# A change to a kernel

A Trainium2 kernel in raw Bass. Each change is traced through the code before it is run; then its result is given, and at the end why.

## The inputs

From the reference program:

~~~python
D_MODEL = 1024
BATCH = 1
SEQ = 256
DEPTH = 2
DEC_BATCH = 1
DEC_SEQ = 256
PAST_LEN = 128
RET_HEADS = 4
RET_HEAD_DIM = 128
RET_WIDTH = RET_HEADS * RET_HEAD_DIM
DIFF_HEADS = 4
DIFF_HEAD_DIM = 64
DIFF_V_DIM = 2 * DIFF_HEAD_DIM
DIFF_WIDTH = DIFF_HEADS * DIFF_V_DIM
MIX_WIDTH = RET_WIDTH + DIFF_WIDTH
IN_COLS = 4 * RET_WIDTH + 3 * DIFF_WIDTH
D_FF = 2816
CHUNK = 128
Q_BLOCK = 128
REL_BUCKETS = 32
REL_MAX_DIST = 128
ROPE_BASE = 10000.0
EPS = 1e-6
kernel_name = "hybrid_retention_diffattn_macaron_encoder"
_drawn_inputs = setup_inputs
def setup_inputs(seed: int = 0) -> dict:
    key = jax.random.key(seed)
    ks = jax.random.split(key, 24)
    f32 = jnp.float32
    nrm = lambda k, s, sc: jax.random.normal(k, s, f32) * sc
    gain = lambda k, s: 1.0 + 0.02 * jax.random.normal(k, s, f32)
    gamma = 1.0 - 2.0 ** (-5.0 - np.arange(RET_HEADS, dtype=np.float32))
    base_logit = jnp.asarray(np.log(gamma / (1.0 - gamma)), f32)
    decay_logit = jnp.broadcast_to(base_logit, (DEPTH, 2, RET_HEADS)) + 0.01 * jax.random.normal(ks[8], (DEPTH, 2, RET_HEADS), f32)
    return {
        "x_prompt": jax.random.normal(ks[0], (BATCH, SEQ, D_MODEL), f32),
        "x_sample": jax.random.normal(ks[1], (DEC_BATCH, DEC_SEQ, D_MODEL), f32),
        "ffn1_norm": gain(ks[2], (DEPTH, D_MODEL)),
        "ffn1_wg": nrm(ks[3], (DEPTH, D_MODEL, D_FF), D_MODEL ** -0.5),
        "ffn1_wu": nrm(ks[4], (DEPTH, D_MODEL, D_FF), D_MODEL ** -0.5),
        "ffn1_wd": nrm(ks[5], (DEPTH, D_FF, D_MODEL), D_FF ** -0.5),
        "mix_norm": gain(ks[6], (DEPTH, D_MODEL)),
        "w_in": nrm(ks[7], (DEPTH, D_MODEL, IN_COLS), D_MODEL ** -0.5),
        "ret_decay_logit": decay_logit,
        "ret_gn_g": gain(ks[9], (DEPTH, RET_WIDTH)),
        "diff_qn_g": gain(ks[10], (DEPTH, 2, DIFF_HEAD_DIM)),
        "diff_kn_g": gain(ks[11], (DEPTH, 2, DIFF_HEAD_DIM)),
        "diff_lambda": nrm(ks[12], (DEPTH, 4, DIFF_HEAD_DIM), 0.1),
        "diff_subln_g": gain(ks[13], (DEPTH, DIFF_V_DIM)),
        "rel_bias_table": nrm(ks[14], (REL_BUCKETS, DIFF_HEADS), 0.1),
        "w_out": nrm(ks[15], (DEPTH, MIX_WIDTH, D_MODEL), MIX_WIDTH ** -0.5),
        "ffn2_norm": gain(ks[16], (DEPTH, D_MODEL)),
        "ffn2_wg": nrm(ks[17], (DEPTH, D_MODEL, D_FF), D_MODEL ** -0.5),
        "ffn2_wu": nrm(ks[18], (DEPTH, D_MODEL, D_FF), D_MODEL ** -0.5),
        "ffn2_wd": nrm(ks[19], (DEPTH, D_FF, D_MODEL), D_FF ** -0.5),
        "final_norm": gain(ks[20], (DEPTH, D_MODEL)),
    }
def setup_inputs(seed=0):
    import zlib
    import numpy as np
    out = dict(_drawn_inputs(seed))
    spreads = {}
    factors = {'ffn1_norm': 3.123,
     'ret_gn_g': 5.029,
     'diff_qn_g': 4.049,
     'diff_kn_g': 4.202,
     'diff_subln_g': 3.411,
     'ffn2_norm': 5.377}
    for name, (base, spread) in spreads.items():
        noise = np.random.default_rng([zlib.crc32(name.encode()), seed]).standard_normal(out[name].shape)
        drawn = base * np.exp(spread * noise) if base else spread * noise
        out[name] = __import__('jax').numpy.asarray(drawn.astype(out[name].dtype))
    for name, factor in factors.items():
        out[name] = (out[name] * factor).astype(out[name].dtype)
    return out
~~~

## The kernel

This version passes the check below. Parts that the changes do not touch are left out, as marked.

~~~python
import math
from contextlib import ExitStack
import numpy as np
import concourse.bass as bass
from concourse import mybir
F32 = mybir.dt.float32
F32R = mybir.dt.float32r
ALU = mybir.AluOpType
ACT = mybir.ActivationFunctionType
AX = mybir.AxisListType
P = 128
DEPTH = 2
SEQ = 256
BATCHES = 2
T = SEQ * BATCHES
# ... lines 16 to 18 left out
NF = D_FF // P
# ... lines 20 to 27 left out
UT = 8
SLOTS = 4
RAW = 2
AHEAD = SLOTS
PROJ_TILES = 28
CLASSIC = 2
FAST = NF - CLASSIC
KH = KD // 2
PLAIN_AT = 8
SPACER = 64
W_AT = (0, UT * P, 2 * UT * P, 3 * UT * P + SPACER)
W_PART = SLOTS * UT * P + SPACER
X_PART = 2 * UT * P
GAP = 56
PAIRED = 2
JS = UT // 2
E_DOWN = 2 * CLASSIC
E_ATT = E_DOWN + KD
E_OUT = E_ATT + PROJ_TILES
E_FFN2 = E_OUT + KD
E_FFN = (0, E_FFN2)
UNITS = E_FFN2 + E_ATT
DOWN_SLOT = (0, 1, 2, 3, 4, 5, 3, 4)
LAST_DOWN_SLOT = (0, 1, 2, 3, 4, 5, 0, 1)
WHOLE = KD // 2
HALVED = KD - WHOLE
FAST_SLOTS = ((0, 1, 2), (3, 4, 5))
CLASSIC_SLOT = (0, 1, 2, 5)
BLOCKS = []
for _c in range(len(CHUNKS)):
    BLOCKS += [("t", _c, _i) for _i in range(0 if _c else CLASSIC, CHUNKS[_c])]
    if _c < PAIRED:
        BLOCKS += [("d", _c, _q) for _q in range(KD // 2)]
NB = len(BLOCKS)
def index(f, b):
# ... lines 63 to 68 stand in the diff
    return E_FFN[f] + E_DOWN + k
RAW_AT, TILES_OF = {}, []
for _f in range(2):
    for _e in range(2 * CLASSIC):
        RAW_AT["e", E_FFN[_f] + _e] = _e % 2
    TILES_OF += [UT] * (2 * CLASSIC)
    for _b in range(NB):
        for _w in range(2):
            RAW_AT["t", index(_f, _b), _w] = 2 * (1 - _b % 2) + _w
    for _k in range(KD):
        RAW_AT["e", down_unit(_f, _k)] = 2 * (1 - _k // 2 % 2) + _k % 2
    TILES_OF += [CHUNKS[-1]] * KD
    if _f == 0:
        for _e in range(PROJ_TILES + KD):
            RAW_AT["e", E_ATT + _e] = _e % 2
        TILES_OF += [UT] * (PROJ_TILES + KD)
assert len(TILES_OF) == UNITS
RAW_LOADS = [sum(r == s for r in RAW_AT.values()) for s in range(2 * RAW)]
RAW_NTH, RAW_BEFORE, _last = {}, {}, {}
for _turn in range(2):
    _count = [0] * (2 * RAW)
    for _key, _r in RAW_AT.items():
        RAW_NTH[_key] = _count[_r]
        RAW_BEFORE[_turn, _key] = _last.get(_r)
        _last[_r] = (_turn, _key)
        _count[_r] += 1
TILES = ([("rg", h) for h in range(HEADS)] + [(k, h) for h in range(HEADS) for k in ("dk", "dq", "dv")]
         + [(k, h) for h in range(HEADS) for k in ("rk", "rq", "rv")])
COLUMN = {"rq": 0, "rk": 4, "rv": 8, "rg": 12, "dq": 16, "dk": 20, "dv": 24}
MIX_ORDER = [("d", 0), ("d", 1), ("d", 2), ("r", 0), ("d", 3), ("r", 1), ("r", 2), ("r", 3)]
STEPS = 31
N_ITEMS = HEADS * BATCHES
SOFTS = 3
def scores_at(n): return 7 + 3 * (n // 2) + n % 2
def turn_at(n): return scores_at(n) + 3
# ... lines 104 to 141 left out
BIAS_BLOCKS = [BLOCKS.index(_b) for _b in (("d", 0, 0), ("d", 0, 3), ("d", 1, 3))]
def build(nc, x, w_gu, w_dn, w_p, w_o, par, lam_vec, table, one_hot, cossin, rel, ident_in, centre_in, y):
    with ExitStack() as ctx:
# ... lines 145 to 179 left out
        with ExitStack() as ffn_only:
# ... lines 181 to 187 left out
            p1_copy = sb_ffn("p1_copy", [P, SEQ])
            u2 = sb_ffn("u2", [P, SEQ])
# ... lines 190 to 226 left out
        first_p6 = odd_out[:, 0:SEQ]
        prod = {1: banks[0][:, 0:SEQ], 2: banks[1][:, 0:SEQ], 6: banks[1][:, SEQ:T], 5: banks[4][:, 0:SEQ],
# ... lines 229 to 247 left out
        def at(signal_, l, n):
            count = per_layer[id(signal_)]
            return l * count + n if count else n
# ... lines 251 to 295 left out
        gate_ready = signal("gate_ready", 2 * NF)
        up_ready = signal("up_ready", 2 * CLASSIC)
        p_done = {q: signal(f"p{q}_done", 2 * NB) for q in range(1, 8)}
        g_hi = signal("g_hi", 2 * NB)
        g_lo = signal("g_lo", 2 * NB)
        t1_done = signal("t1_done", 2 * NB)
        t13_done = signal("t13_done", 2 * NB)
        t13_hi = signal("t13_hi", 2 * NB)
        t13_lo = signal("t13_lo", 2 * NB)
        b22_hi = signal("b22_hi", 2 * NB)
        b22_lo = signal("b22_lo", 2 * NB)
        t1_copied = signal("t1_copied", 2 * NB)
        t2_done = signal("t2_done", 2 * NB)
        t4_done = signal("t4_done", 2 * NB)
        x_hi = signal("x_hi", 4 * NB)
        x_lo = signal("x_lo", 4 * NB)
        p1_copied = signal("p1_copied", 2 * NB)
        c11_done = signal("c11_done", 2 * NB)
        u2_done = signal("u2_done", 2 * NB)
        u43_done = signal("u43_done", 2 * NB)
        c21_done = signal("c21_done", 2 * NB)
        c22_done = signal("c22_done", 2 * NB)
        c12_done = signal("c12_done", 2 * NB)
# ... lines 319 to 351 left out
        max_ready = signal("max_ready", N_ITEMS)
        exp_done = signal("exp_done", N_ITEMS)
        soft_ready = signal("soft_ready", N_ITEMS)
        mixv_done = signal("mixv_done", N_ITEMS)
        o_d_ready = signal("o_d_ready", HEADS)
        o_d_sq = signal("o_d_sq", HEADS)
        sub_rms = signal("sub_rms", HEADS)
        rot_ready = signal("rot_ready", 2 * HEADS)
        ret_mixv = signal("ret_mixv", HEADS)
        ret_sq = signal("ret_sq", HEADS)
        o_ret_free = signal("o_ret_free", HEADS)
        ret_rms = signal("ret_rms", HEADS)
        mix_ready = signal("mix_ready", KD)
        log_exp = signal("log_exp", 2)
        log_done = signal("log_done", 2)
        decay_arg = signal("decay_arg", HEADS)
        decay_exp = signal("decay_exp", HEADS)
        dve_step = signal("dve_step", DVE_STEPS)
        out_dma = signal("out_dma", 0)
        def windows(m, head):
            base = m[:, head, :]
            return bass.AP(base.tensor, base.offset, [list(base.ap[0]), [0, 2], [P, QT], [1, SEQ]])
        def flat(ap):
            return ap.rearrange("p a b -> p (a b)")
        first_tile = [sum(CHUNKS[:c]) for c in range(len(CHUNKS))]
        def tile_of(f, c, i):
            return f * NF + first_tile[c] + i
        def h_update(f, c, k):
            return (f * (len(CHUNKS) + 1) + c) * KD + k
        def down_output(f, k):
            return 2 * f * KD + k
        def raw_tiles(r, n):
            return (raw if r < RAW else raw_x)[:, (r % RAW) * UT * P:((r % RAW) * UT + n) * P]
        def raw_of(b):
            return raw_x if b % 2 == 0 else raw
# ... lines 387 to 392 stand in the diff
            buffer, part, first = (w, W_PART, W_AT[s]) if s < SLOTS else (w_x, X_PART, (s - SLOTS) * UT * P)
            first += shift + at_ * P
            hi, lo = buffer[:, first:first + n * P], buffer[:, part + first:part + first + n * P]
            return hi.rearrange("p (a b) -> p a b", b=P), lo.rearrange("p (a b) -> p a b", b=P)
        def block_tiles(s, n=UT, at_=0):
            return w_tiles(s, n, at_, 0)
        def w_tile(s, k):
            return w_tiles(s, 1, k)[0][:, 0, :]
        def w_low_tile(s, k):
            return w_tiles(s, 1, k)[1][:, 0, :]
        def half_tokens(half):
            return slice(half * SEQ, (half + 1) * SEQ)
        def half_product(half, k):
            return half_banks[k - WHOLE][:, half_tokens(half)]
        def simple_slot(l, e):
            if l == DEPTH - 1 and E_FFN[1] + E_DOWN <= e < E_FFN[1] + E_ATT:
                return LAST_DOWN_SLOT[e - E_FFN[1] - E_DOWN]
            for f in range(2):
                if E_FFN[f] <= e < E_FFN[f] + E_DOWN:
                    return CLASSIC_SLOT[e - E_FFN[f]]
                if E_FFN[f] + E_DOWN <= e < E_FFN[f] + E_ATT:
                    return DOWN_SLOT[(e - E_FFN[f] - E_DOWN) % KD]
            return (e - E_ATT) % SLOTS
        def mixture(r):
            if r == 3:
                return hg_hi[:, 0:KH, SEQ:T], hg_lo[:, 0:KH, SEQ:T]
            s = (2, 0, 1)[r]
            return mix_hi[:, s], mix_lo[:, s]
        def hg_gain(l, f, k):
            if f:
                name = "ffn2_g"
            elif l:
                return next_gain[:, k:k + 1]
            else:
# ... lines 427 to 447 left out
        def _(sp):
# ... lines 449 to 472 left out
            def load_ffn(l, f):
# ... lines 474 to 480 left out
                for b, (kind, c, n) in enumerate(BLOCKS):
# ... lines 482 to 523 left out
        def _(pool):
# ... lines 525 to 545 left out
            def lo_gate(l, f, b):
                m = index(f, b)
                pool.wait_ge(g_hi, at(g_hi, l, m + 1))
                hi, lo_ = block_tiles(FAST_SLOTS[b % 2][0])
# ... lines 550 to 560 left out
            def lo_differences(l, f, b):
                pool.wait_ge(t13_hi, at(t13_hi, l, index(f, b) + 1))
                hi, lo_ = block_tiles(FAST_SLOTS[b % 2][1])
# ... lines 564 to 567 left out
            def lo_b22(l, f, b):
                pool.wait_ge(b22_hi, at(b22_hi, l, index(f, b) + 1))
                hi, lo_ = block_tiles(FAST_SLOTS[b % 2][2], KH, KH)
# ... lines 571 to 577 left out
            def ffn(l, f):
# ... lines 579 to 586 left out
                for b in range(NB):
                    kind, c, i = BLOCKS[b - 1] if b else ("", 0, 0)
                    if kind == "t" and c < PAIRED and i % 2:
                        lo_s2(l, f, c, i // 2)
                    if b + 1 < NB:
# ... lines 592 to 595 left out
                    if b + 2 < NB:
                        lo_gate(l, f, b + 2)
                        differences(l, f, b + 2)
                    elif b + 2 == NB:
# ... lines 600 to 633 left out
        def _(pe):
# ... lines 635 to 742 left out
            def classic_tiles(l, f):
                def norm_statistic():
# ... lines 745 to 748 left out
                    elif f == 0:
# ... lines 750 to 767 left out
            def fast_product(q, at_, half, m_hi, m_lo, low, ks=range(KH), out=None):
                out = prod[q] if out is None else out
                hi, lo_ = block_tiles(at_, KH, KH * half)
                for k in ks:
                    pe.matmul(out, hi[:, k, :], m_hi[:, k, :], start=k == 0, stop=False)
                for k in ks:
                    pe.matmul(out, hi[:, k, :], m_lo[:, k, :], start=False, stop=False)
                pe.wait_ge(*low)
                for k in ks:
                    last = pe.matmul(out, lo_[:, k, :], m_hi[:, k, :], start=False, stop=k == KH - 1)
                if ks[-1] == KH - 1:
                    last.then_inc(p_done[q], 1)
            def blocks_of(rows, half):
                tokens = slice(rows * SEQ, (rows + 1) * SEQ)
                ks = slice(half * KH, (half + 1) * KH)
                return hg_hi[:, ks, tokens], hg_lo[:, ks, tokens]
            def gated_of(parity, rows):
                tokens = slice(rows * SEQ, (rows + 1) * SEQ)
                return [t[:, :, :].rearrange("p (j e) t -> p j e t", e=2)[:, :, parity, tokens] for t in (a_hi, a_lo)]
            def operand(kind, q):
                if kind == "t":
                    return {1: lambda: blocks_of(0, 0), 2: lambda: blocks_of(0, 1), 3: lambda: mixture(3),
                            4: lambda: blocks_of(1, 1), 5: lambda: mixture(1), 6: lambda: mixture(2),
                            7: lambda: mixture(0)}[q]()
                if q in (3, 5):
                    tokens = slice(0, SEQ) if q == 5 else slice(SEQ, T)
                    return s14_h[:, :, tokens], s14_l[:, :, tokens]
                if q == 6:
                    return s2_h[:, :, :], s2_l[:, :, :]
                return gated_of(*{1: (0, 0), 2: (1, 0), 4: (1, 1), 7: (0, 1)}[q])
            def p1(l, f, b):
                m = index(f, b)
                pe.wait_ge(g_hi, at(g_hi, l, m + 1))
                if b:
                    pe.wait_ge(p1_copied, at(p1_copied, l, m))
                else:
                    pe.wait_ge(gate_ready, at(gate_ready, l, tile_of(f, 0, 0) + 1))
                fast_product(1, FAST_SLOTS[b % 2][0], 0, *operand(BLOCKS[b][0], 1), (g_lo, at(g_lo, l, m + 1)))
# ... lines 806 to 819 stand in the diff
                pe.wait_ge(t13_hi, at(t13_hi, l, m + 1))
                if b:
                    pe.wait_ge(c22_done, at(c22_done, l, m))
                else:
                    pe.wait_ge(mix_lo_done, at(mix_lo_done, l, 8 * f + 8))
                fast_product(5, FAST_SLOTS[b % 2][1], 0, *operand(BLOCKS[b][0], 5), (t13_lo, at(t13_lo, l, m + 1)))
            def p7(l, f, b):
                m = index(f, b)
                fast_product(7, FAST_SLOTS[b % 2][1], 1, *operand(BLOCKS[b][0], 7), (t13_lo, at(t13_lo, l, m + 1)))
            def p4(l, f, b):
                m = index(f, b)
                pe.wait_ge(x_hi, at(x_hi, l, 2 * m + 2))
                if b:
                    pe.wait_ge(c12_done, at(c12_done, l, m))
                fast_product(4, t4_slot(b), 0, *operand(BLOCKS[b][0], 4), (x_lo, at(x_lo, l, 2 * m + 2)))
            def p3(l, f, b):
                m = index(f, b)
                pe.wait_ge(b22_hi, at(b22_hi, l, m + 1))
                fast_product(3, FAST_SLOTS[b % 2][2], 1, *operand(BLOCKS[b][0], 3), (b22_lo, at(b22_lo, l, m + 1)))
            def opening_pair(l, f, b):
                m = index(f, b)
                c = BLOCKS[b][1]
                g, t13, x = FAST_SLOTS[b % 2]
                early, late = range(KH - 1), range(KH - 1, KH)
                low = {1: (g_lo, m + 1), 2: (g_lo, m + 1), 3: (b22_lo, m + 1), 4: (x_lo, 2 * m + 2),
                       5: (t13_lo, m + 1), 6: (x_lo, 2 * m + 1), 7: (t13_lo, m + 1)}
# ... lines 846 to 860 stand in the diff
                pe.wait_ge(s14_lo, at(s14_lo, l, mixture_index(f, c, JS - 2) + 1))
                part(3, x, 1, early)
                pe.wait_ge(t13_hi, at(t13_hi, l, m + 1))
                pe.wait_ge(c22_done, at(c22_done, l, m))
                part(7, t13, 1, range(KH))
                part(5, t13, 0, early)
                pe.wait_ge(a_ready, at(a_ready, l, tile_of(f, c, UT - 1) + 1))
                part(2, g, 1, late)
                pe.wait_ge(s14_lo, at(s14_lo, l, mixture_index(f, c, JS - 1) + 1))
                part(5, t13, 0, late)
                part(3, x, 1, late)
                pe.wait_ge(s2_lo, at(s2_lo, l, mixture_index(f, c, JS - 1) + 1))
                part(6, x, 0, late)
                pe.wait_ge(x_hi, at(x_hi, l, 2 * m + 2))
                part(4, t4_slot(b), 0, range(KH))
            def down_part(l, f, k, ks):
                c, n = len(CHUNKS) - 1, CHUNKS[-1]
                if ks[0] == 0:
                    pe.wait_ge(lo_done, at(lo_done, l, down_unit(f, k) + 1))
                    if k >= 2:
                        pe.wait_ge(h_ready, at(h_ready, l, h_update(f, c, k - 2) + 1))
                pe.wait_ge(a_ready, at(a_ready, l, tile_of(f, c, ks[-1]) + 1))
                for i in ks:
                    last = three(down[k % 2], (DOWN_SLOT[k], i), a_hi[:, i, :], a_lo[:, i, :], i == 0, i == n - 1)
                if ks[-1] == n - 1:
                    last.then_inc(out_done, 1)
            def ffn(l, f):
                classic_tiles(l, f)
                for b in range(NB):
                    if first_pair(b):
                        opening_pair(l, f, b)
                        continue
                    p1(l, f, b)
                    p6(l, f, b)
                    p2(l, f, b)
                    p5(l, f, b)
                    p7(l, f, b)
# ... lines 898 to 903 stand in the diff
                down_part(l, f, 1, range(n - 1, n))
                for k in range(2, WHOLE if l + f == DEPTH else KD):
                    down_part(l, f, k, range(0, n))
            def half_down(half, k):
                l, f, n = DEPTH - 1, 1, CHUNKS[-1]
                tokens = half_tokens(half)
                if half == 0:
                    pe.wait_ge(lo_done, at(lo_done, l, down_unit(f, k) + 1))
                else:
                    pe.wait_ge(half_h, at(half_h, 0, k - WHOLE + 1))
                for i in range(n):
                    last = three(half_product(half, k), (LAST_DOWN_SLOT[k], i), a_hi[:, i, tokens], a_lo[:, i, tokens],
                                 i == 0, i == n - 1)
                last.then_inc(half_out, 1)
            def half_statistic(half):
                tokens = half_tokens(half)
                pe.wait_ge(half_acc, at(half_acc, 0, (HALVED - 1) * (half + 1)))
                pe.matmul(half_stats[half][:, tokens], ones[:, :], acc[:, tokens], start=True, stop=False)
                pe.wait_ge(half_sq, at(half_sq, 0, HALVED * (half + 1)))
                pe.matmul(half_stats[half][:, tokens], ones[:, :], up[:, tokens], start=False, stop=True)                    .then_inc(half_stat, 1)
            def attention(l):
                pe.wait_ge(const_in, at(const_in, 0, 16 * 2))
                pe.wait_ge(consts_r, at(consts_r, 0, 2))
                for t in range(STEPS):
                    if t == 0:
                        first_two(l, proj, E_ATT, 1, proj_done)
                    elif t == 1:
                        norm_split_statistic(l, "mix", 0)
                    elif t < PROJ_TILES:
                        s = t % SLOTS
                        pe.wait_ge(lo_done, at(lo_done, l, E_ATT + t + 1))
                        if t >= 3:
                            pe.wait_ge(proj_free, at(proj_free, l, t - 2 if t < 5 else t - 1))
                        last = product(proj[t], s, hg_hi, hg_lo, KD)
# ... lines 938 to 1012 left out
            def out_part(l, outs, ks):
                for o in outs:
                    if ks[0] == 0:
# ... lines 1016 to 1018 left out
                        elif o == 2:
# ... lines 1020 to 1051 left out
        def _(act):
# ... lines 1053 to 1064 left out
            def slot_free(l, f, b, part, product):
                s = FAST_SLOTS[b % 2][part]
                if b >= 2:
                    act.wait_ge(p_done[product], at(p_done[product], l, index(f, b) - 1))
                elif s in CLASSIC_SLOT:
                    act.wait_ge(gu_done, at(gu_done, l, 2 * CLASSIC * f + CLASSIC_SLOT.index(s) + 1))
            def after_first_pair(b):
                return b >= 2 and first_pair(b - 2)
            def hi_gate(l, f, b):
# ... lines 1074 to 1076 left out
                act.activation(columns(block_tiles(FAST_SLOTS[b % 2][0])[0]), raw_tiles(RAW_AT["t", m, 0], UT),
                               ACT.Copy).then_inc(g_hi, 1)
            def hi_differences(l, f, b):
# ... lines 1080 to 1082 left out
                hi = columns(block_tiles(FAST_SLOTS[b % 2][1])[0]).rearrange("p (a b) -> p a b", a=2)
                act.activation(hi, both, ACT.Copy).then_inc(t13_hi, 1)
            def hi_b22(l, f, b):
                raw_wait(l, ("t", index(f, b), 1))
                slot_free(l, f, b, 2, 3)
                hi, _ = block_tiles(FAST_SLOTS[b % 2][2], KH, KH)
                act.activation(columns(hi), raw_block(b, 1, 1), ACT.Copy).then_inc(b22_hi, 1)
            def copy_t1(l, f, b):
                m = index(f, b)
                act.wait_ge(t13_done, at(t13_done, l, m + 1))
                if m:
                    act.wait_ge(x_lo, at(x_lo, l, 2 * m))
                elif l == 0:
                    act.wait_ge(lines_ready, at(lines_ready, 0, 1))
                act.activation(t_sum, raw_block(b, 0, 0), ACT.Copy).then_inc(t1_copied, 1)
            def hi_t2(l, f, b):
                act.wait_ge(t2_done, at(t2_done, l, index(f, b) + 1))
                slot_free(l, f, b, 2, 6 if after_first_pair(b) else 4)
                act.activation(columns(block_tiles(FAST_SLOTS[b % 2][2], KH)[0]), t_sum, ACT.Copy).then_inc(x_hi, 1)
            def hi_t4(l, f, b):
                m = index(f, b)
                act.wait_ge(t4_done, at(t4_done, l, m + 1))
                q = 1 if first_pair(b) else 6
                act.wait_ge(p_done[q], at(p_done[q], l, m + 1))
                act.activation(columns(block_tiles(t4_slot(b), KH)[0]), t_sum, ACT.Copy).then_inc(x_hi, 1)
            def copy_p1(l, f, b):
                m = index(f, b)
                act.wait_ge(p_done[1], at(p_done[1], l, m + 1))
                if m:
                    act.wait_ge(u2_done, at(u2_done, l, m))
                act.activation(p1_copy[:, :], prod[1], ACT.Copy).then_inc(p1_copied, 1)
# ... lines 1114 to 1125 left out
            def silu(l, f, c, i):
                act.wait_ge(gate_ready, at(gate_ready, l, tile_of(f, c, i) + 1))
                act.activation(gated, gated, ACT.Silu).then_inc(silu_done, 1)
            def hi_gated(l, f, c, i):
                if c >= PAIRED:
                    act.wait_ge(act_ready, at(act_ready, l, tile_of(f, c, i) + 1))
                elif i % 2 == 0:
# ... lines 1133 to 1136 left out
            def mix_terms(l, f, r):
                if r:
                    act.wait_ge(mix_lo_done, at(mix_lo_done, l, 8 * f + 2))
                elif f:
# ... lines 1141 to 1169 left out
            def half_square(half, k):
# ... lines 1171 to 1174 left out
                elif half and k < WHOLE + 2:
                    act.wait_ge(half_acc, at(half_acc, 0, HALVED - 1))
                elif k < KD - 1:
# ... lines 1178 to 1235 left out
            def bias_step(step):
# ... lines 1237 to 1239 left out
                elif step == 1:
# ... lines 1241 to 1248 left out
            def opening_tiles(l, f):
# ... lines 1250 to 1266 left out
                elif f == 0:
# ... lines 1268 to 1320 left out
            def block_slot(l, f, b):
                kind, c, i = BLOCKS[b - 1] if b else ("", 0, 0)
# ... lines 1323 to 1329 left out
                if not first_pair(b):
# ... lines 1331 to 1335 left out
                if first_pair(b):
# ... lines 1337 to 1342 left out
                if b + 1 < NB:
# ... lines 1344 to 1347 left out
                    if b + 2 < NB:
                        hi_gate(l, f, b + 2)
                    else:
                        act.wait_ge(p_done[2], at(p_done[2], l, m + 1))
                        split(l, down_unit(f, 0))
                else:
                    act.wait_ge(p_done[7], at(p_done[7], l, m))
                    split(l, down_unit(f, 1))
                    act.wait_ge(p_done[3], at(p_done[3], l, m))
                    split(l, down_unit(f, 2))
                    act.wait_ge(p_done[2], at(p_done[2], l, m + 1))
                    split(l, down_unit(f, 3))
            def ffn(l, f):
                opening_tiles(l, f)
                for b in range(NB):
# ... lines 1363 to 1367 left out
                act.wait_ge(p_done[7], at(p_done[7], l, index(f, NB)))
                split(l, down_unit(f, 4))
                act.wait_ge(p_done[3], at(p_done[3], l, index(f, NB)))
# ... lines 1371 to 1391 left out
            def layer_functions(l, part):
# ... lines 1393 to 1397 left out
                elif part == 2:
# ... lines 1399 to 1500 left out
        def _(dve):
# ... lines 1502 to 1514 left out
            def add_square(l, norm, k):
# ... lines 1516 to 1518 left out
                else:
                    dve.wait_ge(acc_done, at(acc_done, l, norm * KD + k))
                    total = norm_total if k == KD - 1 else acc[:, :]
                    dve.tensor_tensor(total, norm_sq[k % 2], acc[:, :], ALU.add).then_inc(acc_done, 1)
# ... lines 1523 to 1527 left out
            def add_next_square(l, start, k, squares):
# ... lines 1529 to 1531 left out
                else:
                    dve.wait_ge(acc_next_done, at(acc_next_done, l, start + k))
                    dve.tensor_tensor(acc_next[:, :], squares[k % len(squares)], acc_next[:, :], ALU.add)\
                        .then_inc(acc_next_done, 1)
            def add_output(l, count, k, product, half):
                dve.wait_ge(out_done, at(out_done, l, count + 1))
                dve.scalar_tensor_tensor(out=h[:, k, :], in0=product, scalar=half, in1=h[:, k, :], op0=ALU.mult,
                                         op1=ALU.add).then_inc(h_ready, 1)
# ... lines 1540 to 1542 left out
            def mix_sums(l, f, r):
                for k in range(KH):
                    if r < 2:
                        dve.wait_ge(mix_term, at(mix_term, l, 2 * KH * f + KH * r + 2 * (k // 2) + 2))
                    elif k == 0:
# ... lines 1548 to 1551 left out
                    dve.scalar_tensor_tensor(out=total, in0=h[:, kt, rows], scalar=hg_gain(l, f, kt), in1=total,
                                             op0=ALU.mult, op1=ALU.add if r in (1, 3) else ALU.subtract)\
# ... lines 1554 to 1561 left out
            def classic_gate(l, f, i):
                dve.wait_ge(gu_done, at(gu_done, l, 2 * CLASSIC * f + 2 * i + 1))
                if i:
                    dve.wait_ge(a_ready, at(a_ready, l, tile_of(f, 0, i)))
                dve.tensor_tensor(gated, gate_up[i][0], norm(f), ALU.mult).then_inc(gate_ready, 1)
            def classic_up(l, f, i):
                dve.wait_ge(gu_done, at(gu_done, l, 2 * CLASSIC * f + 2 * i + 2))
                if i:
                    dve.wait_ge(act_ready, at(act_ready, l, tile_of(f, 0, i)))
                dve.tensor_copy(up[:, :], gate_up[i][1]).then_inc(up_ready, 1)
            def classic_mult(l, f, i):
                dve.wait_ge(up_ready, at(up_ready, l, CLASSIC * f + i + 1))
                dve.wait_ge(silu_done, at(silu_done, l, tile_of(f, 0, i) + 1))
                gated_product(l, f, 0, i)
            def lo_gated(l, f, c, i):
                dve.wait_ge(a_hi_done, at(a_hi_done, l, tile_of(f, c, i) + 1))
                dve.tensor_tensor(a_lo[:, i, :], gated, a_hi[:, i, :].bitcast(F32), ALU.subtract).then_inc(a_ready, 1)
            def columns(ap):
                return ap.rearrange("p a b -> p (a b)")
            def sum_t2(l, f, b):
                dve.wait_ge(t1_copied, at(t1_copied, l, index(f, b) + 1))
                dve.tensor_tensor(t_sum, t_sum, raw_block(b, 1, 1), ALU.subtract).then_inc(t2_done, 1)
            def sum_t4(l, f, b):
                dve.wait_ge(x_lo, at(x_lo, l, 2 * index(f, b) + 1))
                dve.tensor_tensor(t_sum, t_sum, raw_block(b, 0, 1), ALU.add).then_inc(t4_done, 1)
            def lo_t(l, f, b, which):
                dve.wait_ge(x_hi, at(x_hi, l, 2 * index(f, b) + which + 1))
                hi, lo_ = block_tiles(t4_slot(b) if which else FAST_SLOTS[b % 2][2], KH)
                dve.tensor_tensor(columns(lo_), t_sum, columns(hi).bitcast(F32), ALU.subtract).then_inc(x_lo, 1)
            def second(b):
                return odd_out if BLOCKS[b][0] == "d" else up[:, :]
            def gated_free(l, f, b):
                kind, c, n = BLOCKS[b - 1] if b else ("t", 0, CLASSIC - 1)
                if kind == "t":
                    dve.wait_ge(a_ready, at(a_ready, l, tile_of(f, c, n) + 1))
                else:
                    dve.wait_ge(h_ready, at(h_ready, l, h_update(f, c, 2 * n + 1) + 1))
            def sum_c11(l, f, b):
                m = index(f, b)
                dve.wait_ge(p_done[2], at(p_done[2], l, m + 1))
                dve.wait_ge(p1_copied, at(p1_copied, l, m + 1))
                gated_free(l, f, b)
                dve.tensor_tensor(gated[:, 0:SEQ], prod[2], p1_copy[:, :], ALU.add).then_inc(c11_done, 1)
            def sum_u2(l, f, b):
# ... lines 1606 to 1614 stand in the diff
                dve.wait_ge(u2_done, at(u2_done, l, m + 1))
                if m:
                    dve.wait_ge(c12_done, at(c12_done, l, m))
                base = u2[:, :]
                twice = bass.AP(base.tensor, base.offset, [list(base.ap[0]), [0, 2], [1, SEQ]])
                dve.tensor_tensor(u43[:, :, :], banks[4].rearrange("p (a b) -> p a b", a=2), twice, ALU.add)\
                    .then_inc(u43_done, 1)
            def sum_c22(l, f, b):
                m = index(f, b)
                dve.wait_ge(u43_done, at(u43_done, l, m + 1))
                dve.tensor_tensor(second(b)[:, SEQ:T], prod[5], u43[:, 1, :], ALU.add).then_inc(c22_done, 1)
            def sum_c21(l, f, b):
                m = index(f, b)
                q = 4 if first_pair(b) else 3
                dve.wait_ge(p_done[q], at(p_done[q], l, m + 1))
                dve.tensor_tensor(gated[:, SEQ:T], prod[4], u43[:, 1, :], ALU.add).then_inc(c21_done, 1)
            def sum_c12(l, f, b):
                dve.tensor_tensor(second(b)[:, 0:SEQ], prod[3], u43[:, 0, :], ALU.add).then_inc(c12_done, 1)
            def fast_gate(l, f, b):
                m = index(f, b)
                dve.wait_ge(c11_done, at(c11_done, l, m + 1))
                dve.wait_ge(c21_done, at(c21_done, l, m + 1))
                dve.tensor_tensor(gated, gated, norm(f), ALU.mult).then_inc(gate_ready, 1)
            def fast_mult(l, f, b):
                m = index(f, b)
                _, c, i = BLOCKS[b]
                dve.wait_ge(silu_done, at(silu_done, l, tile_of(f, c, i) + 1))
                dve.wait_ge(c22_done, at(c22_done, l, m + 1))
                dve.wait_ge(c12_done, at(c12_done, l, m + 1))
                if c < PAIRED:
                    gated_product(l, f, c, i)
                    return
                dve.tensor_tensor(gated, gated, up[:, :], ALU.mult).then_inc(unscaled, 1)
                dve.wait_ge(unscaled, at(unscaled, l, f * CHUNKS[-1] + i + 1))
                dve.tensor_tensor(gated, gated, norm(f), ALU.mult).then_inc(act_ready, 1)
# ... lines 1650 to 1657 left out
            def token_difference(l, f, c, i):
                dve.wait_ge(act_ready, at(act_ready, l, tile_of(f, c, i) + 1))
                dve.tensor_tensor(gated[:, SEQ:T], gated[:, 0:SEQ], even[:, SEQ:T], ALU.subtract).then_inc(s3_done, 1)
            def gated_mixtures(l, f, c, i):
                j = mixture_index(f, c, i // 2)
                dve.wait_ge(act_ready, at(act_ready, l, tile_of(f, c, i) + 1))
# ... lines 1664 to 1667 left out
                dve.tensor_tensor(s14[:, 0:SEQ], gated[:, SEQ:T], even[:, SEQ:T], ALU.add).then_inc(s1_done, 1)
                dve.wait_ge(s2_done, at(s2_done, l, j + 1))
                dve.tensor_tensor(s14[:, SEQ:T], gated[:, 0:SEQ], even[:, 0:SEQ], ALU.add).then_inc(s4_done, 1)
# ... lines 1671 to 1673 left out
            def pair_outputs(l, f, b):
                m = index(f, b)
                _, c, q = BLOCKS[b]
                dve.wait_ge(c11_done, at(c11_done, l, m + 1))
# ... lines 1678 to 1683 left out
                for k, out in ((2 * q, gated), (2 * q + 1, odd_out)):
# ... lines 1685 to 1687 left out
                    dve.tensor_tensor(h[:, k, :], out, h[:, k, :], ALU.add).then_inc(h_ready, 1)
            def opening_tiles(l, f):
                first = l + f == 0
                if l and f == 0:
                    norm_low(l - 1, 2)
                    norm_low(l - 1, 3)
                mix_sums(l, f, 0)
                if f:
                    norm_low(l, 1)
                mix_low(l, f, 0)
                mix_sums(l, f, 1)
                mix_low(l, f, 1)
                mix_sums(l, f, 2)
                if first:
                    dve.wait_ge(rms_ready, at(rms_ready, l, 2 * f + 1))
                    classic_gate(l, f, 0)
                    sum_t2(l, f, 0)
                mix_low(l, f, 2)
                if l and f == 0:
                    opening_mean(l)
                    opening_norm(l)
                if not first:
                    dve.wait_ge(rms_ready, at(rms_ready, l, 2 * f + 1))
                    classic_gate(l, f, 0)
                classic_up(l, f, 0)
                if first:
                    lo_t(l, f, 0, 0)
                    mix_sums(l, f, 3)
                else:
                    sum_t2(l, f, 0)
                    mix_sums(l, f, 3)
                    lo_t(l, f, 0, 0)
                sum_t4(l, f, 0)
                mix_low(l, f, 3)
                classic_mult(l, f, 0)
                token_difference(l, f, 0, 0)
                classic_up(l, f, 1)
# ... lines 1725 to 1730 stand in the diff
                lo_t(l, f, 1, 0)
                lo_gated(l, f, 0, 1)
            def opening_mean(l):
                dve.wait_ge(rms_ready, at(rms_ready, l - 1, 4))
                dve.wait_ge(next_stat_done, at(next_stat_done, l, 1))
                dve.tensor_tensor(stat, stat, rms[:, :], ALU.mult).then_inc(half_mean, 1)
                dve.wait_ge(half_mean, at(half_mean, l - 1, 1))
                dve.tensor_tensor(stat, stat, rms[:, :], ALU.mult).then_inc(next_mean, 1)
            def opening_norm(l):
                dve.wait_ge(next_factor, at(next_factor, l - 1, 1))
                dve.tensor_tensor(acc[:, :], stat, rms[:, :], ALU.mult).then_inc(rms_ready, 1)
            def block_slot(l, f, b):
                kind, c, i = BLOCKS[b - 1] if b else ("", 0, 0)
                paired = kind == "t" and c < PAIRED
                following = 0 < b < NB - 1
                opens = first_pair(b)
                if kind == "t":
                    fast_gate(l, f, b - 1)
                    if paired and i % 2 == 0 and i > (0 if c else 2):
                        lo_s14(l, f, c, i // 2 - 1)
                    fast_mult(l, f, b - 1)
                elif kind == "d":
                    pair_outputs(l, f, b - 1)
                if paired and i % 2:
                    gated_mixtures(l, f, c, i)
                if paired and i % 2 == 0:
                    token_difference(l, f, c, i)
                if b and not opens:
                    lo_t(l, f, b, 1)
                if kind == "t":
                    lo_gated(l, f, c, i)
                if opens:
                    lo_s14(l, f, c, i // 2)
                    lo_t(l, f, b, 1)
                    sum_t2(l, f, b + 1)
# ... lines 1766 to 1773 stand in the diff
                if b == 0:
                    lo_s14(l, f, 0, 0)
                sum_u43(l, f, b)
                sum_c22(l, f, b)
                if following and not opens:
                    lo_t(l, f, b + 1, 0)
                    sum_t4(l, f, b + 1)
                if not opens:
                    former_output(l, f, b)
                sum_c21(l, f, b)
                sum_c12(l, f, b)
                if opens:
                    former_output(l, f, b)
            def former_output(l, f, b):
                if l and f == 0 and 2 <= b < 2 + KD:
                    scale_h(l - 1, b - 2)
            def ffn(l, f):
                opening_tiles(l, f)
                for b in range(NB):
                    block_slot(l, f, b)
                c, n = len(CHUNKS) - 1, CHUNKS[-1]
                fast_gate(l, f, NB - 1)
                fast_mult(l, f, NB - 1)
                lo_gated(l, f, c, n - 1)
                if f == 0:
                    dve.wait_ge(par_in, at(par_in, l, 16 * 6))
                for k in range(WHOLE if l + f == DEPTH else KD):
                    add_output(l, down_output(f, k), k, down[k % 2], 0.5)
                    if f == 0:
                        lo_part(l, 1, k, par_at("mix_g", k))
                        add_square(l, 0, k)
                    else:
                        add_square(l, 2, k)
                        if l == DEPTH - 1:
# ... lines 1808 to 1810 left out
            def half_add(half, k):
                tokens = half_tokens(half)
                dve.wait_ge(half_out, at(half_out, 0, HALVED * half + k - WHOLE + 1))
                dve.scalar_tensor_tensor(out=h[:, k, tokens], in0=half_product(half, k), scalar=0.5, in1=h[:, k, tokens],
                                         op0=ALU.mult, op1=ALU.add).then_inc(half_h, 1)
            def half_add_square(half, k):
# ... lines 1817 to 1822 left out
                dve.tensor_tensor(acc[:, tokens], norm_sq[k % 2][:, tokens], acc[:, tokens], ALU.add).then_inc(half_acc, 1)
# ... lines 1824 to 1849 left out
            def layer_functions(l, part, heads=()):
                logit = pr[:, PAR["decay"]]
                neg, mag, z, s_, p_, q_, t_, log_gamma = (lg[:, i, :] for i in range(8))
                if part == 0:
# ... lines 1854 to 1868 left out
                    for i, lv in enumerate(lam_rows):
                        ins = dve.tensor_reduce(lam[:, i:i + 1], lv[:, 0:HALF], AX.X, ALU.add)
# ... lines 1871 to 1876 left out
                elif part == 1:
                    dve.wait_ge(log_done, at(log_done, l, 1))
                    dve.tensor_scalar(s_, z, 2.0, None, ALU.add).then_inc(dve_step, 1)
# ... lines 1880 to 1888 left out
                    for odd in (13, 11, 9, 7, 5, 3):
                        dve.scalar_tensor_tensor(out=q_, in0=q_, scalar=1.0 / odd, in1=p_, op0=ALU.add, op1=ALU.mult)\
                            .then_inc(dve_step, 1)
                        dve.wait_ge(dve_step, next_step(l))
                    dve.scalar_tensor_tensor(out=t_, in0=q_, scalar=1.0, in1=s_, op0=ALU.add, op1=ALU.mult)\
# ... lines 1894 to 1900 left out
                elif part == 2:
                    for i in heads:
# ... lines 1903 to 1905 left out
                        dve.scalar_tensor_tensor(out=decay[:, i, :], in0=o_d[:, 0:WIN], scalar=log_gamma[:, i:i + 1],
                                                 in1=decay[:, i, :], op0=ALU.mult, op1=ALU.add).then_inc(decay_arg, 1)
# ... lines 1908 to 1923 left out
            def attention(l):
# ... lines 1925 to 1929 left out
                for t in range(STEPS):
# ... lines 1931 to 1942 left out
                    if (n := at_step(turn_at, N_ITEMS, t + 1)) is not None:
# ... lines 1944 to 1952 left out
                        for j in range(QT):
                            ins = dve.scalar_tensor_tensor(out=weights[:, 0, j, :], in0=weights[:, 0, j, :],
                                                           scalar=sums[:, j:j + 1], in1=weights[:, 1, j, :],
                                                           op0=ALU.mult, op1=ALU.add)
                        ins.then_inc(soft_ready, 1)
                    if (n := at_step(scores_at, N_ITEMS, t)) is not None:
# ... lines 1959 to 1962 left out
                        dve.tensor_tensor(soft[n % SOFTS], pair[:, :, :].rearrange("p a (j k) -> p a j k", j=QT),
                                          windows(bias, n // 2), ALU.add).then_inc(pair_free, 1)
# ... lines 1965 to 1980 left out
                    if kind == "rv":
# ... lines 1982 to 1984 left out
                        dve.scalar_tensor_tensor(out=v[:, :, hd, :], in0=sums, scalar=-1.0 / P, in1=v[:, :, hd, :],
                                                 op0=ALU.mult, op1=ALU.add).then_inc(centred, 1)
# ... lines 1987 to 2000 left out
                    elif t == DECAYS_SCALED_AT:
                        layer_functions(l, 3)
            def take_over(l, t):
# ... lines 2004 to 2006 left out
                if kind in ("rk", "rq"):
# ... lines 2008 to 2016 left out
                    dve.tensor_tensor(dst, dst, cross, ALU.add).then_inc(rot_ready, 1)
# ... lines 2018 to 2022 left out
                elif kind == "rg":
# ... lines 2024 to 2115 left out
~~~

## The check

Each version is built for the chip and then run in the instruction-level simulator with its race detector on. The run must end, and the outputs must be finite and agree with the reference within bounds. A version can fail by a data race, a semaphore race, a deadlock, NaN or inf, wrong values, a read of memory that it has not written, or a refusal by the build. The simulator fills memory that was never written with NaN and refuses most reads of bytes that still belong to an earlier tile.

## Change 1, to the kernel above

~~~diff
--- before.py
+++ after.py
@@ -63,6 +63,8 @@
     return f * NB + b
 def first_pair(b):
     return BLOCKS[b][0] == "d" and BLOCKS[b][2] == 0
+def apart(b):
+    return first_pair(b) or (b > 0 and BLOCKS[b][0] == BLOCKS[b - 1][0] == "t")
 def mixture_index(f, c, j):
     return (f * PAIRED + c) * JS + j
 def down_unit(f, k):
@@ -387,6 +389,8 @@
         def raw_block(b, which, half):
             at_ = (2 * which + half) * KH * P
             return raw_of(b)[:, at_:at_ + KH * P]
+        def p6_of(b):
+            return first_p6 if apart(b) else prod[6]
         def t4_slot(b):
             return FAST_SLOTS[b % 2][0 if first_pair(b) else 2]
         def w_tiles(s, n=UT, at_=0, shift=PLAIN_AT):
@@ -806,14 +810,22 @@
             def p6(l, f, b):
                 m = index(f, b)
                 pe.wait_ge(x_hi, at(x_hi, l, 2 * m + 1))
-                if b:
-                    pe.wait_ge(u2_done, at(u2_done, l, m))
-                else:
+                if b == 0:
                     pe.wait_ge(mix_lo_done, at(mix_lo_done, l, 8 * f + 6))
                     pe.wait_ge(up_ready, at(up_ready, l, CLASSIC * f + 1))
-                fast_product(6, FAST_SLOTS[b % 2][2], 0, *operand(BLOCKS[b][0], 6), (x_lo, at(x_lo, l, 2 * m + 1)))
+                elif b == 1:
+                    pe.wait_ge(gate_ready, at(gate_ready, l, tile_of(f, 0, 1) + 1))
+                elif first_pair(b - 1):
+                    pe.wait_ge(c11_done, at(c11_done, l, m))
+                else:
+                    pe.wait_ge(u2_done, at(u2_done, l, m))
+                fast_product(6, FAST_SLOTS[b % 2][2], 0, *operand(BLOCKS[b][0], 6), (x_lo, at(x_lo, l, 2 * m + 1)),
+                             out=p6_of(b))
             def p2(l, f, b):
                 m = index(f, b)
+                if apart(b):
+                    pe.wait_ge(c11_done, at(c11_done, l, m))
+                    pe.wait_ge(u2_done, at(u2_done, l, m))
                 fast_product(2, FAST_SLOTS[b % 2][0], 1, *operand(BLOCKS[b][0], 2), (g_lo, at(g_lo, l, m + 1)))
             def p5(l, f, b):
                 m = index(f, b)
@@ -846,15 +858,16 @@
                 def part(q, at_, half, ks):
                     signal_, count = low[q]
                     fast_product(q, at_, half, *operand("d", q), (signal_, at(signal_, l, count)), ks,
-                                 first_p6 if q == 6 else None)
+                                 p6_of(b) if q == 6 else None)
                 pe.wait_ge(g_hi, at(g_hi, l, m + 1))
                 pe.wait_ge(p1_copied, at(p1_copied, l, m))
                 pe.wait_ge(a_ready, at(a_ready, l, tile_of(f, c, UT - 2) + 1))
                 part(1, g, 0, range(KH))
                 pe.wait_ge(x_hi, at(x_hi, l, 2 * m + 1))
                 pe.wait_ge(s2_lo, at(s2_lo, l, mixture_index(f, c, JS - 2) + 1))
+                pe.wait_ge(u2_done, at(u2_done, l, m))
                 part(6, x, 0, early)
-                pe.wait_ge(u2_done, at(u2_done, l, m))
+                pe.wait_ge(c11_done, at(c11_done, l, m))
                 part(2, g, 1, early)
                 pe.wait_ge(b22_hi, at(b22_hi, l, m + 1))
                 pe.wait_ge(c12_done, at(c12_done, l, m))
@@ -898,6 +911,7 @@
                     p4(l, f, b)
                     p3(l, f, b)
                 n = CHUNKS[-1]
+                pe.wait_ge(u2_done, at(u2_done, l, index(f, NB)))
                 down_part(l, f, 0, range(0, n - 1))
                 down_part(l, f, 1, range(0, n - 1))
                 down_part(l, f, 0, range(n - 1, n))
@@ -1606,9 +1620,10 @@
                 m = index(f, b)
                 if m:
                     dve.wait_ge(u43_done, at(u43_done, l, m))
-                if first_pair(b):
-                    dve.wait_ge(p_done[6], at(p_done[6], l, m + 1))
-                dve.tensor_tensor(u2[:, :], first_p6 if first_pair(b) else prod[6], p1_copy[:, :], ALU.add).then_inc(u2_done, 1)
+                dve.wait_ge(p1_copied, at(p1_copied, l, m + 1))
+                q = 6 if apart(b) else 2
+                dve.wait_ge(p_done[q], at(p_done[q], l, m + 1))
+                dve.tensor_tensor(u2[:, :], p6_of(b), p1_copy[:, :], ALU.add).then_inc(u2_done, 1)
             def sum_u43(l, f, b):
                 m = index(f, b)
                 dve.wait_ge(p_done[7], at(p_done[7], l, m + 1))
@@ -1725,6 +1740,7 @@
                 lo_gated(l, f, 0, 0)
                 lo_t(l, f, 0, 1)
                 classic_gate(l, f, 1)
+                sum_u2(l, f, 0)
                 sum_t2(l, f, 1)
                 classic_mult(l, f, 1)
                 gated_mixtures(l, f, 0, 1)
@@ -1766,8 +1782,9 @@
                     lo_t(l, f, b + 1, 0)
                     sum_t4(l, f, b + 1)
                 sum_c11(l, f, b)
-                sum_u2(l, f, b)
-                if b == 0:
+                if b:
+                    sum_u2(l, f, b)
+                else:
                     sum_t4(l, f, 1)
                 if following and not opens:
                     sum_t2(l, f, b + 1)
~~~

### Trace

1. Hunks in order.
 - New `apart(b)`: true for a first pair and for a "t" block after a "t" block.
 - New `p6_of(b)`: `first_p6` (`odd_out[:, 0:SEQ]`) if apart, else `prod[6]` (bank 1, upper half).
 - PE `p6`: waits recast, `out=p6_of(b)`.
 - PE `p2`: waits on `c11_done` and `u2_done` when apart.
 - `opening_pair`: `u2_done` wait moved before part 6, `c11_done` wait before part 2.
 - PE `ffn`: `u2_done` wait before the down parts.
 - DVE `sum_u2`: waits on `p1_copied` and on `p_done[6]` or `p_done[2]`.
 - DVE opening: `sum_u2(l, f, 0)` after `classic_gate(l, f, 1)`.
 - DVE `block_slot`: `sum_u2` only for b > 0.

2. Block list. NF = 22 and UT = 8; taking CHUNKS as 8, 8, 6, blocks 0-5 are t, 6-9 d, 10-17 t, 18-21 d, 22-27 t, so NB = 28. Apart: 1-5, 6, 11-17, 18, 23-27. Not apart: 0, 7-10, 19-22. At b = 0, `first_pair` is false and `b > 0` is false, so no index reaches -1 in `apart`.

3. Bank 1 at b = 0. p6(0) and p2(0) both write bank 1. `sum_u2(0)` waits for `p_done[2]` at m+1, so the PE has finished both before DVE reads. `sum_c11(0)` also waits for `p_done[2]`. The next writer of bank 1 is p2(1), which waits for c11_done 1 and u2_done 1. Both readers are closed, even though their order on DVE is now swapped.

4. Block 1. p6(1) writes `odd_out` after `gate_ready` of classic tile 1 (count 2 at l = 0, f = 0). Could classic readers still be in that bank? `classic_up(1)` and `classic_gate(1)` are the readers of `gate_up[1]`, and the DVE list issues the up copy first. `gate_ready` 2 comes from the later instruction on a strict FIFO engine. The alias of `odd_out` is in left-out lines; the wait fits it being the gate bank of tile 1.

5. Middle block 3. p6(3) writes `odd_out`, whose last reader is `sum_u2(2)`; `pe.wait_ge(u2_done, at(u2_done, l, m))` covers it. p2(3) writes bank 1, last read by `sum_c11(2)`; its added wait covers that. `sum_u2(3)` waits for `p_done[6]` and reads the `odd_out` bank while the PE may run p5 in bank 4. Different banks, so no collision.

6. Block 6, first pair. Part 6 writes `odd_out` after u2_done 6, which covers `sum_u2(5)`. Part 2 early writes bank 1 after c11_done 6. `sum_c22(6)` writes `odd_out[:, SEQ:T]`, the same bank: it waits on u43, which waits on `u2_done` m+1, hence on `p_done[6]` of this block. Closed.

7. Block 7. p6(7) goes to bank 1. Its readers in block 6 are only `sum_c11(6)`, since u2(6) used `odd_out`; the branch `first_pair(b - 1)` waits on c11_done. Blocks 8 to 10 wait on u2_done, issued behind `sum_c11` on DVE, and both read bank 1 before it. The d outputs in `odd_out` are undisturbed, because p6 stays in bank 1.

8. Blocks 10 and 11. Block 10 is not apart, so `pair_outputs(9)`, run in slot 10, reads `odd_out` while p6(10) is in bank 1. p6(11) writes `odd_out` after u2_done 11, and `sum_u2(10)` sits in DVE slot 10 behind `pair_outputs`. No overlap.

9. Last block, 27. `sum_u2(27)` reads `odd_out`; the down banks may alias it. The new PE wait on `at(u2_done, l, index(f, NB))` asks for 28 at f = 0 and 56 at f = 1, exactly the counts then reached. DVE reaches slot 27's `sum_u2` without needing a down product, so no cycle.

10. u2 and its count. `sum_u2(0)` at f = 1 waits for u43_done 28, the last reader of u2. The call count stays one per block: opening for 0, `if b:` for the rest. `sum_u43(0)` waits u2_done 1. No semaphore gains a second producing engine.

11. Does `sum_u2(0)` deadlock in the opening? It needs p1(0), p6(0), p2(0). Those need gate_ready 1, up_ready 1, x_hi 1, x_lo 1, mix_lo_done 6, g_hi and g_lo. On DVE, `classic_gate(0)`, `classic_up(0)`, `lo_t(0, 0)` and `mix_low` 2 all precede it. `lo_t(l, f, 0, 1)`, also ahead, already depends on `p_done[6]` through `hi_t4`. The PE needs nothing from `classic_mult(1)` for p2(0).

12. It also needs `p1_copied` 1. If ScalarE issued `copy_p1(0)` behind `hi_gated` of classic tile 1, that would wait on `s4_done` from `gated_mixtures(l, f, 0, 1)`, now behind `sum_u2(0)`, and a cycle would form. The placement is in left-out lines. `hi_t4(0)` must come before silu of tile 1, because `lo_t(0, 1)` precedes `classic_gate(1)`; p1(0) is finished before p6(0), so the copy can sit there too. No printed line settles it.

13. p1_copy. `copy_p1(1)` waits for `p_done[1]` 2 and u2_done 1. u2_done 1 formerly implied c11(0) was done; now `sum_c11(0)`, which reads `p1_copy`, comes later. p1(1) waits only for g_hi, p1_copied and g_lo, and p4(0) and p3(0) do not wait on c11(0). So the printed semaphores leave copy against c11(0) open. It closes only if ScalarE issues silu of block 0 before `copy_p1(1)`: silu waits on `gate_ready` from `fast_gate(0)`, which waits on c11_done. That order is also in left-out lines. For b ≥ 1, c11 still precedes u2.

14. Operands. Reading `odd_out` and an SBUF `p1_copy` keeps one PSUM tensor input on VectorE. `fast_product` with `out` set uses `start` at k = 0, and each group finishes before the other half of its bank starts: p6 ends before p2. Legal.

15. Weighing. The printed bank handovers all close. The riskiest access is `copy_p1(1)` over `p1_copy` against `sum_c11(0)`, which rests on an unseen ScalarE order; `act.wait_ge(gate_ready, ...)` in `silu` closes it if issued first. Second is the unseen place of `copy_p1(0)`, with deadlock as its form. Neither fault follows from a printed line, so the forecast is a pass, with a race or a deadlock as the residual risks.

Verdict before the run: it passes the check (chance of passing: 62 in 100).

### Result

The version passed the check. It also gave the right result on a Trainium2 chip.

## Why change 1 passed

A near version failed with a data race:

~~~text
PsumBankConflict: PSUM bank conflict (core 0): DVE READ(bank1) and the earlier PE WRITE(bank1) both use PSUM bank 1, partitions 0-31, and nothing orders them: the earlier instruction is PE instruction #154 and engine DVE is only synchronized with PE instructions through #142.
Prior Instruction I-3168 :  PE Matmult out=[dt.float32@bank1_set:[[512, 128], [1, 256]]] in=[dt.float32r@hg_hi_set+3584:[[4096, 128], [1, 256]], dt.float32r@w_set+5056:[[8328, 128], [1, 128]]] start_tensor_calc=False stop_tensor_calc=True tile_size=(128, 128) tile_position=(0, 0)  update:S[p2_done]++1
[cut]
~~~

From that version to this one:

~~~diff
--- before.py
+++ after.py
@@ -1622,5 +1622,6 @@
                     dve.wait_ge(u43_done, at(u43_done, l, m))
                 dve.wait_ge(p1_copied, at(p1_copied, l, m + 1))
-                dve.wait_ge(p_done[6], at(p_done[6], l, m + 1))
+                q = 6 if apart(b) else 2
+                dve.wait_ge(p_done[q], at(p_done[q], l, m + 1))
                 dve.tensor_tensor(u2[:, :], p6_of(b), p1_copy[:, :], ALU.add).then_inc(u2_done, 1)
             def sum_u43(l, f, b):
~~~

The tightest place is block 0. `apart(0)` is false, so p6(0) writes `prod[6]` = `banks[1][:, SEQ:T]` and p2(0) writes `banks[1][:, 0:SEQ]` straight after it. `sum_u2(l, f, 0)` now runs in the opening, ahead of `sum_c11(0)`, whose `p_done[2]` wait formerly came first. The line that keeps it right is `q = 6 if apart(b) else 2` with the `p_done[q]` wait: the read of bank 1 starts only after p2(0) has finished.

Of the product counts, the near version waited on `p_done[6]` alone, beside `p1_copied`. Its message shows a DVE read of bank 1 against the PE write that updates `p2_done`, PE #154, with DVE synchronized through #142. The gap of 12 is one `fast_product` (3 passes of KH = 4), so #142 is likely the last matmul of p6(0). The DVE instruction is not named. It is likely `sum_u2(0)`, since in the other blocks that are not apart `sum_c11` waits for `p_done[2]` first.

The columns are disjoint, but the deciding rule is the Trainium skill's PSUM page: two engines may not use one bank × quadrant at once. The message says the same. In apart blocks p6 sits in `first_p6`, so `p_done[6]` suffices there, and p2 waits for `c11_done` and `u2_done` before it reuses bank 1.

The trace in hindsight. The forecast was right. Step 3 decided it: it names the bank shared by p6(0) and p2(0) and the `p_done[2]` wait, the very line the near version lacks. Step 14 is false in "p6 ends before p2": in `opening_pair`, `part(2, g, 1, early)` and `part(2, g, 1, late)` both come before `part(6, x, 0, late)`; those groups are safe because p6 is in `odd_out` and p2 in bank 1. Step 13 is too strong in "It closes only if": `hi_t4` of block 1 waits for `t4_done`, which `sum_t4(l, f, 1)` raises behind `sum_c11(0)` on the in-order VectorE, so issuing it before `copy_p1(1)` would close the gap as well. Steps 4, 12 and 13 rested on left-out lines. The clean run settles for the simulator the two doubts of steps 12 and 13: `copy_p1(0)` forms no cycle, and `copy_p1(1)` is ordered against `sum_c11(0)`.

To carry over. When a change moves a PSUM read ahead of an instruction whose wait used to cover it, check that the read still waits for the last matmul into the whole bank, the other half's product included, and not only for the product it reads, unless the PE waits for the read before it issues that other matmul.
